# A change to a kernel

A Trainium2 kernel in Tile. Each change is traced through the code before it is run; then its result is given, and at the end why.

## The inputs

From the reference program:

~~~python
D_MODEL = 1024
BATCH = 1
SEQ = 512
DEPTH = 1
CHUNK = 64
D_MIX = D_MODEL
D_A = D_MIX // 2
D_B = D_MIX - D_A
H_A = 8
DH_A = D_A // H_A
H_B = 8
DH_B = D_B // H_B
SGU_BLOCK = 128
Q_BLOCK = 128
D_FF = 2816
N_SUB = 3
OFF_Z_A = 0
OFF_Q = 2 * D_A
OFF_K = OFF_Q + D_B
OFF_V = OFF_K + D_B
OFF_F = OFF_V + D_B
N_IN = OFF_F + H_B
EPS = 1e-6
NEG_INF = -1e30
kernel_name = 'hybrid_sgu_fox_macaron_block'
_first_inputs = setup_inputs
_narrow_inputs = setup_inputs
_drawn_inputs = setup_inputs
def setup_inputs(seed: int = 0) -> dict:
    key = jax.random.key(seed)
    ks = jax.random.split(key, 20)
    f32 = jnp.float32
    n = lambda k, shape, s: jax.random.normal(k, shape, f32) * s
    return {
        'x': n(ks[0], (BATCH, SEQ, D_MODEL), 1.0),
        'c': n(ks[1], (BATCH, D_MODEL), 1.0),
        'w_ada': n(ks[2], (DEPTH, D_MODEL, N_SUB * 3 * D_MODEL), 0.1 * D_MODEL ** -0.5),
        'b_ada': n(ks[3], (DEPTH, N_SUB * 3 * D_MODEL), 0.01),
        'norm_pre_g': 1.0 + n(ks[4], (DEPTH, N_SUB, D_MODEL), 0.02),
        'norm_post_g': 1.0 + n(ks[5], (DEPTH, N_SUB, D_MODEL), 0.02),
        'ffn_w_gate': n(ks[6], (DEPTH, 2, D_MODEL, D_FF), D_MODEL ** -0.5),
        'ffn_w_up': n(ks[7], (DEPTH, 2, D_MODEL, D_FF), D_MODEL ** -0.5),
        'ffn_w_down': n(ks[8], (DEPTH, 2, D_FF, D_MODEL), D_FF ** -0.5),
        'w_in': n(ks[9], (DEPTH, D_MODEL, N_IN), D_MODEL ** -0.5),
        'sgu_ln_g': 1.0 + n(ks[10], (DEPTH, D_A), 0.02),
        'sgu_ln_b': n(ks[11], (DEPTH, D_A), 0.02),
        'sgu_w': n(ks[12], (DEPTH, H_A, SGU_BLOCK, SGU_BLOCK), SGU_BLOCK ** -0.5),
        'sgu_b': 1.0 + n(ks[13], (DEPTH, H_A, SGU_BLOCK), 0.02),
        'fox_b_f': 2.0 + n(ks[14], (DEPTH, H_B), 0.5),
        'gnorm_a_g': 1.0 + n(ks[15], (DEPTH, D_A), 0.02),
        'gnorm_b_g': 1.0 + n(ks[16], (DEPTH, D_B), 0.02),
        'w_out': n(ks[17], (DEPTH, D_MIX, D_MODEL), D_MIX ** -0.5),
    }
def setup_inputs(seed=0):
    import zlib
    import numpy as np
    out = dict(_first_inputs(seed))
    spreads = {}
    factors = {'norm_post_g': 2.973,
     'sgu_ln_g': 8.0,
     'sgu_ln_b': 8.0,
     'sgu_b': 7.465,
     'gnorm_a_g': 5.815,
     'gnorm_b_g': 5.674}
    for name, (base, spread) in spreads.items():
        noise = np.random.default_rng([zlib.crc32(name.encode()), seed]).standard_normal(out[name].shape)
        drawn = base * np.exp(spread * noise) if base else spread * noise
        out[name] = __import__('jax').numpy.asarray(drawn.astype(out[name].dtype))
    for name, factor in factors.items():
        out[name] = (out[name] * factor).astype(out[name].dtype)
    return out
def setup_inputs(seed=0):
    out = dict(_narrow_inputs(seed))
    wider = {'sgu_ln_g': 6.95, 'sgu_ln_b': 6.8, 'sgu_b': 6.5, 'gnorm_a_g': 4.9, 'gnorm_b_g': 4.91}
    for name, times in wider.items():
        mean = out[name].mean()
        out[name] = (mean + times * (out[name] - mean)).astype(out[name].dtype)
    return out
def setup_inputs(seed=0):
    import zlib
    import numpy as np
    out = dict(_drawn_inputs(seed))
    spreads = {}
    factors = {}
    for name, (base, spread) in spreads.items():
        noise = np.random.default_rng([zlib.crc32(name.encode()), seed]).standard_normal(out[name].shape)
        drawn = base * np.exp(spread * noise) if base else spread * noise
        out[name] = __import__('jax').numpy.asarray(drawn.astype(out[name].dtype))
    for name, factor in factors.items():
        out[name] = (out[name] * factor).astype(out[name].dtype)
    return out
~~~

## The kernel

This version passes the check below.

~~~python
from contextlib import ExitStack
import numpy as np
import concourse.bass as bass
import concourse.tile as tile
from concourse import mybir
from concourse._compat import with_exitstack
F32 = mybir.dt.float32
F32R = mybir.dt.float32r
BF16 = mybir.dt.bfloat16
I32 = mybir.dt.int32
AF = mybir.ActivationFunctionType
ALU = mybir.AluOpType
AX = mybir.AxisListType
P = 128
D = 1024
KT = D // P
T = 512
TT = T // P
HT = T // 2
FF = 2816
NF = FF // P
GROUPS = (range(0, 7), range(7, 14), range(14, 22))
NH = 8
DH = 64
NVF = NH * (DH + 1)
EPS = 1e-6
AHEAD = 2
LAG = 1
MM = 1 / 2400
FILL = (1.5, 1.7, 1.5, 1.4)
NDVE = 4
FIRST_K = {
    0: [(0, (0, 1))],
    1: [(0, (1, 2))],
    2: [(0, (2, 3))],
    3: [(0, (3, 4)), (1, (0, 4))],
    4: [(0, (4, 5)), (1, (4, 5))],
    5: [(0, (5, 6)), (1, (5, 6)), (2, (0, 6))],
    6: [(0, (6, 7)), (1, (6, 7)), (2, (6, 7))],
    7: [(0, (7, 8)), (1, (7, 8)), (2, (7, 8))],
}
WSLOT = 1040
GSLOT = 1024
HALVES = (slice(0, HT), slice(HT, T))
ALL = slice(0, T)
C_GPRE, C_GPOST, C_BADA, C_C, C_GA, C_GB, C_BS = 0, 24, 48, 120, 128, 132, 136
NCOL = 144
@with_exitstack
def kernel_body(ctx: ExitStack, tc: tile.TileContext, a: dict, out: bass.AP):
    nc = tc.nc
    PSUM = bass.MemoryType.PSUM
    cst = ctx.enter_context(tc.tile_pool(name="cst", bufs=1))
    xp = ctx.enter_context(tc.tile_pool(name="xp", bufs=4))
    hp_ = ctx.enter_context(tc.tile_pool(name="hp", bufs=8))
    yp_ = ctx.enter_context(tc.tile_pool(name="yp", bufs=4))
    wp = ctx.enter_context(tc.tile_pool(name="wp", bufs=8))
    rp = ctx.enter_context(tc.tile_pool(name="rp", bufs=2))
    t2p = ctx.enter_context(tc.tile_pool(name="t2p", bufs=4))
    c1p = ctx.enter_context(tc.tile_pool(name="c1p", bufs=1))
    smp = ctx.enter_context(tc.tile_pool(name="smp", bufs=2))
    ps_mm = ctx.enter_context(tc.tile_pool(name="ps_mm", bufs=6, space=PSUM))
    ps_ax = ctx.enter_context(tc.tile_pool(name="ps_ax", bufs=2, space=PSUM))
    def xtile(shape, dt, name):
        return xp.tile(shape, dt, tag="x", name=name)
    def htile(shape, dt, name):
        return hp_.tile(shape, dt, tag="h", name=name)
    def ytl(shape, dt, name):
        return yp_.tile(shape, dt, tag="y", name=name)
    def wtile(shape, dt, name):
        return wp.tile(shape, dt, tag="w", name=name)
    def t2(name, dt=F32):
        return t2p.tile([P, T], dt, tag="t2", name=name)
    def c1(name, dt=F32):
        return c1p.tile([P, HT], dt, tag="c1", name=name, bufs=5)
    def psmm(name):
        return ps_mm.tile([P, T], F32, tag="mm", name=name)
    def psax(name):
        return ps_ax.tile([P, T], F32, tag="ax", name=name)
    cols = cst.tile([P, NCOL], F32, name="cols")
    nc.sync.dma_start(cols, a["cols"])
    k128 = cst.tile([P, 3 * P], F32, name="k128")
    nc.sync.dma_start(k128, a["k128"])
    ident, fold, ones_d = (k128[:, i * P : (i + 1) * P] for i in range(3))
    eps_col = cst.tile([P, 1], F32, name="eps_col")
    nc.vector.memset(eps_col, EPS)
    x = []
    for k in range(KT):
        xk = cst.tile([P, T], F32, name=f"x{k}", tag=f"x{k}")
        nc.sync.dma_start(xk, a["xT"][:, k, :])
        x.append(xk)
    one_col = cst.tile([P, 1], F32, name="one_col")
    nc.vector.memset(one_col, 1.0)
    side = []
    def beside(gen):
        th = [gen, 0.0]
        side.append(th)
        return th
    def tick(us):
        for th in list(side):
            th[1] += us
            while th[1] > 0:
                step = next(th[0], None)
                if step is None:
                    side.remove(th)
                    break
                th[1] -= step
    def finish_side(th):
        for _ in th[0]:
            pass
        if th in side:
            side.remove(th)
    loads = []
    def expect(src, width):
        loads.append((src, width))
    arrived = []
    def load_next():
        if loads:
            src, width = loads.pop(0)
            raw = rp.tile([P, 2 * WSLOT], F32, tag="raw", name="raw")
            nc.sync.dma_start(raw[:, :width], src)
            arrived.append(raw)
    class Pair:
        def __init__(self, n):
            self.n, self.raw, self.u, self.done = n, arrived.pop(0), [None, None], 0
        def hi(self, j, alloc=None):
            w = [P, 2, WSLOT] if alloc is None else [P, 2, D]
            self.u[j] = (alloc or wtile)(w, F32R, "wu")
            nc.scalar.copy(self.u[j][:, 0, : self.n], self.raw[:, j * self.n : (j + 1) * self.n])
        def lo(self, j, eng=None):
            u, n = self.u[j], self.n
            (eng or nc.vector).tensor_sub(u[:, 1, :n], self.raw[:, j * n : (j + 1) * n], u[:, 0, :n].bitcast(F32))
            self.done += 1
            if self.done == 2:
                load_next()
    def pair(n, eng=None, alloc=None):
        p = Pair(n)
        for j in range(2):
            p.hi(j, alloc)
            p.lo(j, eng)
        return p.u
    def mm3(ps, lh, ll, rh, rl, start, stop):
        nc.tensor.matmul(ps, lhsT=lh, rhs=rh, start=start, stop=False)
        nc.tensor.matmul(ps, lhsT=lh, rhs=rl, start=False, stop=False)
        nc.tensor.matmul(ps, lhsT=ll, rhs=rh, start=False, stop=stop)
        return 3 * ps.shape[-1] * MM
    def rsqrt_col(dst, ms, shape, tag, scale=1.0):
        m, w, q, r = (smp.tile(shape, F32, tag=f"{tag}{i}", name=f"rs{i}") for i in range(4))
        nc.vector.tensor_scalar(m, ms, scale, EPS, op0=ALU.mult, op1=ALU.add)
        nc.vector.tensor_scalar(w.bitcast(I32), m.bitcast(I32), -0.5, float(0x5F3759DF), op0=ALU.mult, op1=ALU.add)
        nc.vector.tensor_mul(q, w, w)
        nc.vector.tensor_mul(q, q, m)
        nc.vector.tensor_scalar(r, q, 0.37551878, -1.2521337, op0=ALU.mult, op1=ALU.add)
        nc.vector.tensor_mul(q, q, r)
        nc.vector.scalar_tensor_tensor(w, q, 1.8766152, w, op0=ALU.add, op1=ALU.mult)
        nc.vector.scalar_tensor_tensor(q, w, -0.5, w, op0=ALU.mult, op1=ALU.mult)
        nc.vector.tensor_mul(q, q, m)
        nc.vector.scalar_tensor_tensor(dst, q, 1.5, w, op0=ALU.add, op1=ALU.mult)
    def rsqrt_row(ms, scale=1.0, gap=()):
        r = c1p.tile([P, HT], F32, tag="rstd", name="rstd", bufs=2)
        w, q = c1("rsw"), c1("rsq")
        nc.scalar.activation(w, ms, AF.Abs_reciprocal_sqrt, bias=eps_col, scale=scale)
        for g in gap:
            g()
        nc.vector.scalar_tensor_tensor(q, w, -0.5 * scale, w, op0=ALU.mult, op1=ALU.mult)
        nc.vector.scalar_tensor_tensor(q, ms, EPS / scale, q, op0=ALU.add, op1=ALU.mult)
        nc.vector.scalar_tensor_tensor(r, q, 1.5, w, op0=ALU.add, op1=ALU.mult)
        return r
    class SumSq:
        def __init__(self):
            self.acc = c1p.tile([P, HT], F32, tag="ssum", name="ssum", bufs=2)
            self.first = True
        def add(self, src):
            if self.first:
                nc.scalar.activation(self.acc, src, AF.Square)
                self.first = False
            else:
                sq = c1("sq")
                nc.scalar.activation(sq, src, AF.Square)
                nc.gpsimd.tensor_add(self.acc, self.acc, sq)
    sc = cst.tile([P, KT], F32, name="sc")
    nc.scalar.activation(sc, cols[:, C_C : C_C + KT], AF.Silu)
    mod = cst.tile([P, 9 * KT], F32, name="mod")
    G1 = [cst.tile([P, KT], F32, name=f"G1_{i}") for i in range(3)]
    G2 = [cst.tile([P, KT], F32, name=f"G2_{i}") for i in range(3)]
    def mod_load(kt):
        raws = []
        for i in range(2):
            raw = htile([P, 2, KT // 2, P], F32, "mraw0")
            src = a["w_ada"][0:2, kt, :, i * D // 2 : (i + 1) * D // 2]
            nc.sync.dma_start(raw, src.rearrange("j p (k n) -> p j k n", n=P))
            raws.append(raw)
        return raws
    def mod_first(kt, raws):
        work = ytl([P, 4, 2, P], F32, "mwork")
        acc = work[:, 0]
        for k in range(KT):
            src, by = raws[k // 4][:, :, k % 4, :], sc[:, k : k + 1]
            if k == 0:
                nc.vector.tensor_scalar(acc, src, by, None, op0=ALU.mult)
            elif k < NDVE:
                nc.vector.scalar_tensor_tensor(acc, src, by, acc, op0=ALU.mult, op1=ALU.add)
            else:
                pr = work[:, 1 + (k - NDVE) % 3]
                nc.scalar.activation(pr, src, AF.Copy, scale=by)
                if k > NDVE:
                    nc.gpsimd.tensor_add(pr, pr, work[:, 1 + (k - NDVE - 1) % 3])
                if k == KT - 1:
                    nc.gpsimd.tensor_add(acc, acc, pr)
        return acc
    def mod_sum(kt, acc):
        ps = psax("ps_mod")
        for j in range(2):
            nc.tensor.matmul(ps[:, j : j + 1], lhsT=acc[:, j], rhs=one_col, start=True, stop=True)
        for j in range(2):
            m = j * KT + kt
            nc.vector.tensor_add(mod[:, m : m + 1], ps[:, j : j + 1], cols[:, C_BADA + m : C_BADA + m + 1])
        mod_scale(0, slice(kt, kt + 1))
    red = {}
    def mod_load_late(j, kt, spare):
        raw = htile([P, D], F32, "mrawh") if spare else rp.tile([P, D], F32, tag="mraw", name="mraw", bufs=1)
        nc.sync.dma_start(raw, a["w_ada"][j, kt])
        return j, kt, raw
    def mod_late(j, kt, raw):
        rv = raw.rearrange("p (k n) -> p k n", k=KT)
        acc = c1p.tile([P, P], F32, tag="macc", name="macc", bufs=2)
        nc.vector.tensor_scalar(acc, rv[:, 0, :], sc[:, 0:1], None, op0=ALU.mult)
        for k in range(1, KT):
            yield 1
            nc.vector.scalar_tensor_tensor(acc, rv[:, k, :], sc[:, k : k + 1], acc, op0=ALU.mult, op1=ALU.add)
        yield 1
        tr = c1p.tile([P, P], F32, tag="mtr", name="mtr", bufs=2)
        nc.vector.transpose(tr, acc)
        yield 1
        if kt == 0:
            red[j] = smp.tile([P, 4 * KT], F32, tag="mred", name="mred")
        nc.vector.reduce_sum(red[j][:, 4 * kt : 4 * kt + 4], tr.rearrange("p (b r) -> p b r", r=32), axis=AX.X)
    def mod_fold(j):
        ps = psax("ps_mod")
        nc.tensor.matmul(ps[:, : 4 * KT], lhsT=fold, rhs=red[j], start=True, stop=True)
        for b in range(4):
            q = slice(32 * b, 32 * b + 32)
            src = ps[q, : 4 * KT].rearrange("p (t b) -> p t b", b=4)[:, :, b]
            nc.vector.tensor_add(mod[q, j * KT : (j + 1) * KT], src, cols[q, C_BADA + j * KT : C_BADA + (j + 1) * KT])
        if j % 3 == 2:
            mod_gate(j // 3)
        elif j % 3 == 1:
            mod_scale(j // 3, slice(0, KT))
    def mod_scale(i, ks):
        j = (3 * i + 1) * KT
        nc.vector.scalar_tensor_tensor(
            G1[i][:, ks], mod[:, j + ks.start : j + ks.stop], 1.0, cols[:, C_GPRE + i * KT + ks.start : C_GPRE + i * KT + ks.stop],
            op0=ALU.add, op1=ALU.mult)
    def mod_gate(i):
        j = (3 * i + 2) * KT
        nc.vector.scalar_tensor_tensor(
            G2[i], mod[:, j : j + KT], 1.0, cols[:, C_GPOST + i * KT : C_GPOST + (i + 1) * KT], op0=ALU.add, op1=ALU.mult)
        if i != 1:
            nc.vector.tensor_scalar(G2[i], G2[i], 0.5, None, op0=ALU.mult)
    xm = [None] * KT
    def shift(i, k):
        return mod[:, 3 * i * KT + k : 3 * i * KT + k + 1]
    def row_rstd(ssum, scale=1.0, gap=()):
        ps = psax("ps_stat")
        nc.tensor.matmul(ps[:, :HT], lhsT=ones_d, rhs=ssum, start=True, stop=True)
        return rsqrt_row(ps[:, :HT], scale, gap)
    def finish(i, cs, ysl, ss, gaps=((), ())):
        yield 1.0
        r = row_rstd(ss.acc, 1.0, gaps[0])
        yield 2.0
        ss2 = SumSq()
        z = [None] * KT
        for k in range(KT + 1):
            if k < KT:
                z[k] = c1("z")
                nc.vector.scalar_tensor_tensor(z[k], ysl(k, cs), G2[i][:, k : k + 1], r, op0=ALU.mult, op1=ALU.mult)
            if k:
                xs = x[k - 1][:, cs]
                nc.vector.tensor_add(xs, xs, z[k - 1])
                ss2.add(xs)
                yield 0.85
        yield 1.0
        r = row_rstd(ss2.acc, 1.0, gaps[1])
        yield 1.6
        yield from modulate(i + 1, cs, r)
    def modulate(i, cs, rstd):
        t = [None] * KT
        for k in range(KT + 2):
            if k < KT:
                if cs.start == 0 and k % 2 == 0:
                    xmt = xtile([P, 2, 2, T], F32R, f"xm{k}")
                    xm[k], xm[k + 1] = xmt[:, 0], xmt[:, 1]
                t[k] = c1("xt")
                nc.vector.scalar_tensor_tensor(t[k], x[k][:, cs], G1[i][:, k : k + 1], rstd, op0=ALU.mult, op1=ALU.mult)
                nc.scalar.activation(xm[k][:, 0, cs], t[k], AF.Identity, bias=shift(i, k))
            if k >= 2:
                nc.vector.scalar_tensor_tensor(xm[k - 2][:, 1, cs], t[k - 2], shift(i, k - 2),
                                               xm[k - 2][:, 0, cs].bitcast(F32), op0=ALU.add, op1=ALU.subtract)
                yield 0.9
    def finish_last(cs, ysl, ss):
        yield 1.0
        r = row_rstd(ss.acc)
        yield 2.0
        z = [None] * KT
        for k in range(KT + 1):
            if k < KT:
                z[k] = c1("z")
                nc.vector.scalar_tensor_tensor(z[k], ysl(k, cs), G2[2][:, k : k + 1], r, op0=ALU.mult, op1=ALU.mult)
            if k:
                xs = x[k - 1][:, cs]
                nc.vector.tensor_add(xs, xs, z[k - 1])
                nc.sync.dma_start(out[:, k - 1, cs], xs)
                yield 0.8
    def ffn(s, i, nskew, begun, units, behind, hook, half_done):
        h = [None] * NF
        ytile = {}
        def ysl(m, cs):
            return ytile[m // 2][:, m % 2, cs]
        def gate_up(f, cs, mods=lambda: None):
            n = cs.stop - cs.start
            if f in begun:
                pg, pu = begun.pop(f)
            else:
                pg, pu = psmm("pg"), psmm("pu")
                for ps, u in zip((pg, pu), units[f]):
                    for k in range(KT):
                        c = slice(k * P, (k + 1) * P)
                        w = mm3(ps[:, :n], u[:, 0, c], u[:, 1, c], xm[k][:, 0, cs], xm[k][:, 1, cs], k == 0, k == KT - 1)
                        if k % 4 == 3:
                            tick(4 * w)
            if h[f] is None:
                h[f] = htile([P, 2, T], F32R, f"h{f}")
            sg = t2("sg")[:, :n]
            nc.scalar.activation(sg, pg[:, :n], AF.Silu)
            nc.vector.tensor_mul(sg, sg, pu[:, :n])
            nc.scalar.copy(h[f][:, 0, cs], sg)
            mods()
            nc.vector.tensor_sub(h[f][:, 1, cs], sg, h[f][:, 0, cs].bitcast(F32))
        order = [o for o in ffn_order() if o[0] not in units]
        def ahead():
            if order:
                key, n = order.pop(0)
                units[key] = pair(n)
        if begun:
            ahead()
        for g, fs in enumerate(GROUPS):
            fs = list(fs)
            sk = fs[:nskew] if g == 0 else []
            for cs in HALVES if sk else ():
                for f in sk:
                    gate_up(f, cs)
                    if cs.start:
                        units.pop(f)
                        ahead()
                    else:
                        hook(f)
                if cs.start == 0:
                    finish_side(behind)
            for f in fs[len(sk):]:
                last, early = f == fs[-1], f in begun
                gate_up(f, ALL, (lambda: None) if last or early else (lambda: between(2 if g < 2 else 1, g < 2)))
                units.pop(f)
                ahead()
                if last:
                    between(2 if g < 2 else 1, g < 2)
            nk = len(fs)
            final = g == len(GROUPS) - 1
            for cs in HALVES if final else (ALL,):
                n = cs.stop - cs.start
                ss = SumSq() if final else None
                for m in range(KT):
                    u = units[g, m // 2 * 2][m % 2]
                    ps = psmm("pd")
                    for kk, f in enumerate(fs):
                        c = slice(kk * P, (kk + 1) * P)
                        w = mm3(ps[:, :n], u[:, 0, c], u[:, 1, c], h[f][:, 0, cs], h[f][:, 1, cs], kk == 0, kk == nk - 1)
                        if kk % 4 == 3:
                            tick(4 * w)
                    if g == 0:
                        if m % 2 == 0:
                            ytile[m // 2] = ytl([P, 2, T], F32, f"y{m // 2}")
                        nc.scalar.copy(ysl(m, cs), ps)
                    else:
                        nc.vector.tensor_add(ysl(m, cs), ysl(m, cs), ps[:, :n])
                    if final:
                        ss.add(ysl(m, cs))
                        if i == 0 and cs.start:
                            hook(m)
                        elif i == 0 and m % 2 == 1:
                            between(1)
                    else:
                        if m % 2 == 1:
                            ahead()
                            between(2, g == 0 or m < KT - 1)
                if final:
                    half_done(cs, ysl, ss)
    def ffn_order():
        for g, fs in enumerate(GROUPS):
            for f in fs:
                yield f, D
            for m in range(0, KT, 2):
                yield (g, m), len(fs) * P
    def expect_ffn(s):
        for key, n in ffn_order():
            expect(a["wgu"][s, key] if isinstance(key, int) else a[f"wd{key[0]}"][s, key[1] // 2], 2 * n)
    expect_ffn(0)
    for i in range(2):
        expect(a["wvf"][i], 4 * NVF)
    for j in range(2):
        for i in range(2):
            expect(a["wz"][j, i], 4 * T)
    expect(a["wqk"][0], 2 * D)
    expect(a["wsT"], NH * P)
    expect(a["trisel"], T + NH)
    for hp in range(1, NH // 2):
        expect(a["wqk"][hp], 2 * D)
    for j in range(2):
        for i in range(2):
            expect(a["wo"][j, i], 4 * T)
    expect_ffn(1)
    ctx.enter_context(tc.manual_schedule())
    m0 = []
    for k in range(4):
        m0.append(mod_load(k))
        if k in (0, 2):
            load_next()
    first = {}
    ss0 = t2("ss0")
    for k in range(KT):
        sq = ss0 if k == 0 else t2("sq0")
        nc.scalar.activation(sq, x[k], AF.Square)
        if k:
            nc.vector.tensor_add(ss0, ss0, sq)
    ps0 = psax("ps_stat")
    nc.tensor.matmul(ps0, lhsT=ones_d, rhs=ss0, start=True, stop=True)
    acc0 = {0: mod_first(0, m0[0])}
    rs0 = [rsqrt_row(ps0[:, cs]) for cs in HALVES]
    pend = {}
    def first_matmuls(k):
        for f, (k0, k1) in FIRST_K[k]:
            if f not in pend:
                pend[f] = psmm("pg"), psmm("pu")
            for kk in range(k0, k1):
                for ps, u in zip(pend[f], first[f]):
                    c = slice(kk * P, (kk + 1) * P)
                    mm3(ps, u[:, 0, c], u[:, 1, c], xm[kk][:, 0, :], xm[kk][:, 1, :], kk == 0, kk == KT - 1)
    for k in range(KT):
        if k % 4 == 0:
            xr = wtile([P, 4, T], F32, "xr")
        for r, cs in zip(rs0, HALVES):
            nc.vector.tensor_mul(xr[:, k % 4, cs], x[k][:, cs], r)
        if k in (0, 3, 5):
            f = len(first)
            first[f] = pair(D, nc.gpsimd if f == 2 else None)
        if k + 4 < KT:
            m0.append(mod_load(k + 4))
        if k + 1 < KT:
            acc0[k + 1] = mod_first(k + 1, m0[k + 1])
        mod_sum(k, acc0[k])
        if k % 2 == 0:
            xmt = xtile([P, 2, 2, T], F32R, f"xm{k}")
        xm[k] = xmt[:, k % 2]
        g = G1[0][:, k : k + 1]
        t = t2("xt0")
        nc.scalar.activation(xm[k][:, 0, :], xr[:, k % 4, :], AF.Identity, scale=g, bias=shift(0, k))
        nc.scalar.activation(t, xr[:, k % 4, :], AF.Identity, scale=g, bias=shift(0, k))
        nc.vector.tensor_sub(xm[k][:, 1, :], t, xm[k][:, 0, :].bitcast(F32))
        if k:
            first_matmuls(k - 1)
    first_matmuls(KT - 1)
    late = [(j, kt) for j in (2, 4, 3, 5, 7, 6, 8) for kt in range(KT)]
    held, folds = [], []
    def between(n, spare=False):
        while folds and folds[0][1] >= LAG:
            mod_fold(folds.pop(0)[0])
        for f in folds:
            f[1] += 1
        if n and late and not held:
            held.append(mod_load_late(*late.pop(0), False))
        now, held[:n] = held[:n], []
        gens = [mod_late(*t) for t in now]
        while any([next(g, 0) for g in gens]):
            pass
        folds.extend([j, 0] for j, kt, raw in now if kt == KT - 1)
        while late and len(held) < 1 + spare:
            held.append(mod_load_late(*late.pop(0), len(held) == 1))
    pv = [None] * 4
    def mix_hi(j):
        if j % 2 == 0:
            pv[j // 2] = Pair(2 * NVF if j < 4 else 2 * T)
        pv[j // 2].hi(j % 2)
    def mix_lo(j, eng=None):
        pv[j // 2].lo(j % 2, eng)
    def first_hook(m):
        if m < 4:
            mix_hi(m)
        elif m < 6:
            mix_lo(m - 2, nc.gpsimd)
        else:
            mix_hi(m - 2)
    chain = []
    def first_half_done(cs, ysl, ss):
        if cs.start == 0:
            gaps = (), (lambda: mix_lo(0), lambda: mix_lo(1))
        else:
            gaps = (lambda: mix_lo(4),), (lambda: mix_lo(5),)
        chain.append(beside(finish(0, cs, ysl, ss, gaps)))
    ffn(0, 0, 0, pend, {f: None for f in pend}, None, first_hook, first_half_done)
    kb16 = cst.tile([P, 2 * P], BF16, name="kb16")
    nc.sync.dma_start(kb16, a["kb16"])
    id16, msk16 = kb16[:, 0:P], kb16[:, P : 2 * P]
    fb = cst.tile([P, NH], F32, name="fb")
    nc.sync.dma_start(fb, a["rows"][0:1, 2 * T : 2 * T + NH].partition_broadcast(P))
    vaug = [None] * TT
    flog = cst.tile([P, TT, NH], F32, name="flog")
    vt, ut = [None] * 2, [None] * 2
    def vsl(tt):
        return vt[tt // 2][:, tt % 2, :]
    def usl(tt):
        return ut[tt // 2][:, tt % 2, :]
    def do_vf(tt, wvf):
        ts_ = slice(tt * P, (tt + 1) * P)
        hw = NVF // 2
        vaug[tt] = htile([P, NH, 2 * DH], F32R, f"va{tt}")
        for hf in range(2):
            ps = psmm("pvf")
            for k in range(KT):
                w = wvf[k // 2]
                o = (k % 2) * NVF + hf * hw
                c = slice(o, o + hw)
                t = mm3(ps[:, :hw], xm[k][:, 0, ts_], xm[k][:, 1, ts_], w[:, 0, c], w[:, 1, c], k == 0, k == KT - 1)
                if k % 4 == 3:
                    tick(4 * t)
            src = ps[:, :hw].rearrange("p (h e) -> p h e", e=DH + 1)
            for par in range(2):
                dst = vaug[tt][:, 4 * hf + par : 4 * hf + 4 : 2, :]
                hi, lo = (dst[:, :, 0:DH], dst[:, :, DH:]) if par == 0 else (dst[:, :, DH:], dst[:, :, 0:DH])
                sv = src[:, par::2, 0:DH]
                nc.scalar.copy(hi, sv)
                nc.vector.tensor_sub(lo, sv, hi.bitcast(F32))
            nc.vector.tensor_add(flog[:, tt, 4 * hf : 4 * hf + 4], src[:, :, DH], fb[:, 4 * hf : 4 * hf + 4])
    def zmm(wz, tt):
        ps = psmm("pz")
        ts_ = slice(tt * P, (tt + 1) * P)
        for k in range(KT):
            w = wz[k // 2]
            c = slice((k % 2) * T, (k % 2 + 1) * T)
            t = mm3(ps, xm[k][:, 0, ts_], xm[k][:, 1, ts_], w[:, 0, c], w[:, 1, c], k == 0, k == KT - 1)
            if k % 2 == 1:
                tick(2 * t)
        return ps
    def do_zu(tt, wz):
        ps = zmm(wz, tt)
        if tt % 2 == 0:
            ut[tt // 2] = htile([P, 2, T], F32, f"u{tt // 2}")
        nc.scalar.activation(usl(tt), ps, AF.Gelu_apprx_tanh)
    def spread(n, done, us):
        p = Pair(n)
        done.extend([p.u])
        for j in range(2):
            p.hi(j)
            p.lo(j)
            yield us
    finish_side(chain[0])
    mix_hi(6)
    mix_hi(7)
    mix_lo(6, nc.gpsimd)
    mix_lo(7, nc.gpsimd)
    wvf = pv[0].u + pv[1].u
    wzu = pv[2].u + pv[3].u
    for tt in (0, 1):
        do_vf(tt, wvf)
    for tt in (0, 1):
        do_zu(tt, wzu)
    finish_side(chain[1])
    for tt in (2, 3):
        do_vf(tt, wvf)
    lnr = ytl([P, 2, T], F32, "lnr")
    nc.sync.dma_start(lnr[:, 0, :], a["rows"][0:1, 0:T].partition_broadcast(P))
    nc.sync.dma_start(lnr[:, 1, :], a["rows"][0:1, T : 2 * T].partition_broadcast(P))
    got = []
    def zv_weights():
        for i in range(2):
            yield from spread(2 * T, got, 2.3)
    th = beside(zv_weights())
    for tt in (2, 3):
        do_zu(tt, wzu)
    finish_side(th)
    wzv = got[0] + got[1]
    wsh = ytl([P, NH, P], F32R, "wsh")
    wsl = ytl([P, NH, P], F32R, "wsl")
    tri = t2("tri", F32R)
    sel = cst.tile([P, NH], F32R, name="sel")
    wqk = {}
    def mixer_weights():
        yield 2.0
        p = Pair(D)
        wqk[0] = p.u
        for j in range(2):
            p.hi(j)
            p.lo(j)
            yield 2.5
        wsr = arrived.pop(0)
        wsv = wsr[:, : NH * P].rearrange("p (h i) -> p h i", h=NH)
        nc.gpsimd.memset(wsv[64:128, :, 0:64], 0.0)
        nc.scalar.copy(wsh, wsv)
        nc.gpsimd.tensor_sub(wsl, wsv, wsh.bitcast(F32))
        load_next()
        yield 5.0
        traw = arrived.pop(0)
        nc.scalar.copy(tri, traw[:, 0:T])
        nc.scalar.copy(sel, traw[:, T : T + NH])
        load_next()
        yield 0.1
    vsplit = []
    def norm_v(j):
        if not vsplit:
            vsplit.extend(wtile([P, TT, T], F32R, n) for n in ("vh", "vl"))
        vh, vl = vsplit
        r = smp.tile([P, 2], F32, tag="vr", name="vr")
        rsqrt_col(r, ag[j][:, :, 1], [P, 2], "vrs")
        yield 2.0
        for i in range(2):
            v = vsl(2 * j + i)
            nc.vector.tensor_scalar(v, v, ag[j][:, i, 0:1], r[:, i : i + 1], op0=ALU.subtract, op1=ALU.mult)
            nc.gpsimd.tensor_mul(v, v, lnr[:, 0, :])
            nc.gpsimd.tensor_add(v, v, lnr[:, 1, :])
        yield 3.0
        for i in range(2):
            v, tt = vsl(2 * j + i), 2 * j + i
            nc.scalar.copy(vh[:, tt, :], v)
            nc.vector.tensor_sub(vl[:, tt, :], v, vh[:, tt, :].bitcast(F32))
            yield 2.6
    while folds:
        mod_fold(folds.pop(0)[0])
    thw = beside(mixer_weights())
    ag, norms = [None] * 2, []
    for tt in range(TT):
        ps = zmm(wzv, tt)
        if tt % 2 == 0:
            vt[tt // 2] = htile([P, 2, T], F32, f"vt{tt // 2}")
            ag[tt // 2] = smp.tile([P, 2, 2], F32, tag="ag", name="ag")
        nc.scalar.activation(vsl(tt), ps, AF.Gelu_apprx_tanh)
        st = smp.tile([P, 6], F32, tag="bn", name="bn")
        nc.vector.bn_stats(st, vsl(tt))
        nc.vector.bn_aggr(ag[tt // 2][:, tt % 2, :], st)
        if tt % 2 == 1:
            norms.append(beside(norm_v(tt // 2)))
    finish_side(thw)
    cum = cst.tile([P, T], F32R, name="cum")
    def gates():
        fv = flog.rearrange("p t h -> p (t h)")
        fab = smp.tile([P, TT * NH], F32, tag="fab", name="fab", bufs=1)
        nc.vector.scalar_tensor_tensor(fab, fv, -1.0, fv, op0=ALU.mult, op1=ALU.max)
        nc.scalar.activation(fab, fab, AF.Exp, scale=-1.0)
        nc.scalar.activation(fab, fab, AF.Ln, bias=one_col)
        yield 3.0
        nc.vector.scalar_tensor_tensor(fv, fv, 0.0, fab, op0=ALU.min, op1=ALU.subtract)
        lf = smp.tile([P, TT, 2, NH], F32R, tag="lf", name="lf", bufs=1)
        nc.scalar.copy(lf[:, :, 0, :], flog)
        nc.vector.tensor_sub(lf[:, :, 1, :], flog, lf[:, :, 0, :].bitcast(F32))
        nc.gpsimd.memset(cum.bitcast(F32), 0.0)
        yield 3.0
        psc = psax("psc")
        for tt in range(TT):
            nc.tensor.matmul(psc[0 : 2 * NH, tt * P :], lhsT=lf[:, tt].rearrange("p a h -> p (a h)"),
                             rhs=tri[:, : T - tt * P], start=tt == 0, stop=tt == TT - 1)
        nc.scalar.copy(cum[0:16], psc[0:16])
        nc.vector.tensor_sub(cum[32:48], psc[0:16], cum[0:16].bitcast(F32))
        yield 0.1
    qk = []
    wo = {}
    def project_qk(hp):
        d = wtile([P, 2, 2, T], F32R, f"qk{hp}")
        qk.append((d[:, 0], d[:, 1]))
        last = hp == NH // 2 - 1
        for i, scale in enumerate((0.125, 1.0)):
            w = wqk[hp][i]
            ps = psmm("pqk")
            for k in range(KT):
                c = slice(k * P, (k + 1) * P)
                t = mm3(ps, w[:, 0, c], w[:, 1, c], xm[k][:, 0, :], xm[k][:, 1, :], k == 0, k == KT - 1)
                if last and i == 1 and k % 2 == 1:
                    if k % 4 == 1:
                        p = Pair(D)
                        wo[0, k // 4] = p.u
                    p.hi(k // 2 % 2, xtile)
                    p.lo(k // 2 % 2, nc.gpsimd)
                yield t
            nc.scalar.activation(d[:, i, 0, :], ps, AF.Copy, scale=scale)
            nc.vector.scalar_tensor_tensor(d[:, i, 1, :], ps, scale, d[:, i, 0, :].bitcast(F32), op0=ALU.mult, op1=ALU.subtract)
        if hp + 1 < NH // 2:
            wqk[hp + 1] = pair(D, nc.gpsimd)
    def scores(h, qb):
        q, k_ = qk[h // 2]
        rows = slice(h % 2 * DH, (h % 2 + 1) * DH)
        nk = (qb + 1) * P
        n = max(nk, 2 * P)
        qs = slice(qb * P, (qb + 1) * P)
        ps = psmm("ps_s")
        t = mm3(ps[:, :n], q[rows, 0, qs], q[rows, 1, qs], k_[rows, 0, :n], k_[rows, 1, :n], True, False)
        nc.tensor.matmul(ps[:, :n], lhsT=sel[:, h : h + 1].broadcast_to([P, P]), rhs=cum[:, :n], start=False, stop=False)
        nc.tensor.matmul(ps[:, qs], lhsT=id16, rhs=msk16, start=False, stop=True)
        nmx = smp.tile([P, 1], F32, tag="nmx", name="nmx", bufs=4)
        nc.vector.tensor_reduce(nmx, ps[:, :nk], axis=AX.X, op=ALU.max, negate=True)
        p = t2("p")
        den = smp.tile([P, 1], F32, tag="den", name="den", bufs=4)
        nc.scalar.activation(p[:, :nk], ps[:, :nk], AF.Exp, bias=nmx, accum_out=den)
        tick(t * 4 / 3)
        return p, den
    def normalise(qb, p, den):
        nk = (qb + 1) * P
        nc.vector.reciprocal(den, den)
        nc.vector.tensor_scalar(p[:, :nk], p[:, :nk], den, None, op0=ALU.mult)
    COLS = [{}, {}]
    for c in range(2):
        for kb in range(2 * c + 2):
            for qb in range(max(kb, 2 * c), 2 * c + 2):
                COLS[c][kb, qb] = len(COLS[c])
    pt = {}
    def transpose_p(h, qb, p):
        c = qb // 2
        nb = len(COLS[c])
        if c == 0:
            if (h // 2, 0) not in pt:
                pt[h // 2, 0] = wtile([P, 2, 2, nb, P], F32R, "pta")
            t = pt[h // 2, 0][:, h % 2]
        else:
            if (h, 1) not in pt:
                pt[h, 1] = wtile([P, 2, nb, P], F32R, "ptb")
            t = pt[h, 1]
        ps = psax("ps_t")
        for kb in range(qb + 1):
            ks = slice(kb * P, (kb + 1) * P)
            nc.tensor.transpose(ps[:, ks], p[:, ks], ident)
        first_col = COLS[c][0, qb]
        pv_ = ps[:, : (qb + 1) * P].rearrange("p (b q) -> p b q", q=P)
        runs = [(0, qb + 1)] if qb % 2 == 0 else [(0, qb), (qb, qb + 1)]
        for b0, b1 in runs:
            c0 = COLS[c][b0, qb]
            cols_ = slice(c0, c0 + 2 * (b1 - b0) - 1, 2)
            nc.scalar.copy(t[:, 0, cols_, :], pv_[:, b0:b1, :])
            nc.vector.tensor_sub(t[:, 1, cols_, :], pv_[:, b0:b1, :], t[:, 0, cols_, :].bitcast(F32))
        tick((qb + 1) * 0.107)
    ypt = [None] * 2
    ssb = [None, None]
    def ypl(hp):
        return ypt[hp // 2][:, hp % 2, :]
    def values(hp, c):
        cs = HALVES[c]
        if hp % 2 == 0 and c == 0:
            ypt[hp // 2] = ytl([P, 2, T], F32, f"yp{hp // 2}")
        for h in (2 * hp, 2 * hp + 1):
            t = pt[hp, 0][:, h % 2] if c == 0 else pt[h, 1]
            rows = slice(h % 2 * DH, (h % 2 + 1) * DH)
            other = slice((1 - h % 2) * DH, (2 - h % 2) * DH)
            ps = psmm("ps_y")
            for kb in range(2 * c + 2):
                q0 = max(kb, 2 * c)
                c0, n = COLS[c][kb, q0], 2 * c + 2 - q0
                for j in range(2):
                    nc.tensor.matmul(ps[:, (q0 - 2 * c) * P : HT], lhsT=vaug[kb][:, h, :], rhs=t[:, j, c0 : c0 + n, :],
                                     start=kb == 0 and j == 0, stop=kb == 2 * c + 1 and j == 1)
            yo = c1("yo")
            nc.scalar.copy(yo[rows], ps[other, :HT])
            nc.vector.tensor_add(ypl(hp)[rows, cs], ps[rows, :HT], yo[rows])
        tick((2 * c + 1.5) * 0.43)
        if hp == 0:
            ssb[c] = c1p.tile([P, HT], F32, tag="ssum", name="ssb", bufs=2)
            nc.scalar.activation(ssb[c], ypl(hp)[:, cs], AF.Square)
        else:
            sq = c1("sqb")
            nc.scalar.activation(sq, ypl(hp)[:, cs], AF.Square)
            (nc.gpsimd if hp < NH // 2 - 1 else nc.vector).tensor_add(ssb[c], ssb[c], sq)
    ya = []
    ra = smp.tile([P, TT], F32, tag="ra", name="ra", bufs=1)
    def spatial():
        vh, vl = vsplit
        for h in range(NH):
            hs = slice(h * DH, (h + 1) * DH)
            ps = psmm("pgt")
            t = mm3(ps[:, :HT], wsh[:, h, :], wsl[:, h, :], vh[:, :, hs], vl[:, :, hs], True, True)
            for j in range(2):
                uv = ut[j][:, :, hs]
                g = ps[:, j * P : (j + 1) * P].rearrange("p (n c) -> p n c", n=2)
                nc.vector.scalar_tensor_tensor(uv, g, cols[:, C_BS + h : C_BS + h + 1], uv, op0=ALU.add, op1=ALU.mult)
            yield t
    def spatial_norm():
        sa = smp.tile([P, TT], F32, tag="sa", name="sa", bufs=1)
        for tt in range(TT):
            nc.scalar.activation(t2("sqa"), usl(tt), AF.Square, accum_out=sa[:, tt : tt + 1])
            yield 1.5
        rsqrt_col(ra, sa, [P, TT], "ars", 1.0 / 512)
        yield 2.5
        for tt in range(TT):
            nc.vector.tensor_scalar(usl(tt), usl(tt), ra[:, tt : tt + 1], None, op0=ALU.mult)
            yield 1.5
    def spatial_turn():
        finish_side(thn)
        for ct in range(4):
            ps = psmm("pyt")
            for tt in range(TT):
                nc.tensor.transpose(ps[:, tt * P : (tt + 1) * P], usl(tt)[:, ct * P : (ct + 1) * P], ident)
            y_ = htile([P, 2, T], F32R, f"ya{ct}")
            gcol = cols[:, C_GA + ct : C_GA + ct + 1]
            nc.scalar.activation(y_[:, 0, :], ps, AF.Identity, scale=gcol)
            nc.vector.scalar_tensor_tensor(y_[:, 1, :], ps, gcol, y_[:, 0, :].bitcast(F32), op0=ALU.mult, op1=ALU.subtract)
            ya.append(y_)
            yield 0.43
    yt = [[None] * 2, [None] * 2]
    yb = [None] * 2
    def ysl2(m, cs):
        return yt[0 if cs.start == 0 else 1][m // 4][:, m % 4, :]
    def out_mm(ps, m, j, c, start, stop):
        w = wo[j, m // 4][m % 4 // 2]
        for k in range(4):
            o = slice((m % 2) * T + k * P, (m % 2) * T + (k + 1) * P)
            s = ya[k][:, :, HALVES[c]] if j == 0 else yb[c][k]
            t = mm3(ps, w[:, 0, o], w[:, 1, o], s[:, 0], s[:, 1], start and k == 0, stop and k == 3)
        return 4 * t
    def out_first(ss):
        for m in range(KT):
            if m % 2 == 0:
                ps = ps_mm.tile([P, 2, HT], F32, tag="mm", name="po")
            t = out_mm(ps[:, m % 2], m, 0, 0, True, True)
            if m % 4 == 0:
                yt[0][m // 4] = ytl([P, 4, HT], F32, f"ya{m // 4}")
            if m % 2 == 1:
                nc.scalar.copy(yt[0][m // 4][:, m % 4 - 1 : m % 4 + 1, :], ps)
            yield t
        finish_side(chain[2])
        for m in range(KT):
            ps = psmm("po")
            t = out_mm(ps[:, :HT], m, 1, 0, True, True)
            nc.vector.tensor_add(ysl2(m, HALVES[0]), ysl2(m, HALVES[0]), ps[:, :HT])
            ss.add(ysl2(m, HALVES[0]))
            yield t
    def norm_b(c):
        cs = HALVES[c]
        if c == 0:
            d = wtile([P, NH // 2, 2, HT], F32R, "yba")
            yb[c] = [d[:, hp] for hp in range(NH // 2)]
        else:
            ds = [htile([P, 2, 2, HT], F32R, "ybb") for _ in range(2)]
            yb[c] = [ds[hp // 2][:, hp % 2] for hp in range(NH // 2)]
        yield 0.8
        r = row_rstd(ssb[c], 2.0)
        yield 2.0
        for hp in range(NH // 2):
            t = c1("ybt")
            nc.vector.scalar_tensor_tensor(t, ypl(hp)[:, cs], cols[:, C_GB + hp : C_GB + hp + 1], r, op0=ALU.mult, op1=ALU.mult)
            nc.scalar.copy(yb[c][hp][:, 0], t)
            nc.vector.tensor_sub(yb[c][hp][:, 1], t, yb[c][hp][:, 0].bitcast(F32))
            yield 1.0
    def wo_weights():
        for i in range(2):
            p = Pair(D)
            wo[1, i] = p.u
            for j in range(2):
                p.hi(j)
                p.lo(j, nc.gpsimd)
                yield 3.0
    th = beside(gates())
    for t in project_qk(0):
        tick(t)
    finish_side(th)
    for n in norms:
        finish_side(n)
    for t in spatial():
        tick(t)
    thn = beside(spatial_norm())
    fill, owed = iter(()), 0.0
    def run_fill(us):
        nonlocal owed
        owed += us
        while owed > 0:
            t = next(fill, None)
            if t is None:
                owed = 0.0
                break
            tick(t)
            owed -= t
    def chained(*gens):
        for g in gens:
            yield from g
    order = []
    for hp in range(NH // 2):
        order += [(2 * hp + e, 2 * c + b) for c in range(2) for b in range(2) for e in range(2)]
    done = {}
    sso = SumSq()
    for i in range(len(order) + AHEAD):
        if i < len(order):
            h, qb = order[i]
            if i % 8 == 0:
                for t in fill:
                    tick(t)
                hp = h // 2
                if hp == 0:
                    fill, share = project_qk(1), FILL[0]
                elif hp == 1:
                    fill, share = chained(project_qk(2), spatial_turn()), FILL[1]
                elif hp == 2:
                    fill, share = project_qk(3), FILL[2]
                else:
                    fill, share = out_first(sso), FILL[3]
                    beside(wo_weights())
            p, den = scores(h, qb)
            run_fill(share / 2)
            normalise(qb, p, den)
            done[i] = h, qb, p
        if i >= AHEAD:
            h, qb, p = done.pop(i - AHEAD)
            transpose_p(h, qb, p)
            run_fill(share / 2)
            if h % 2 == 1 and qb % 2 == 1:
                values(h // 2, qb // 2)
                if h == NH - 1:
                    chain.append(beside(norm_b(qb // 2)))
    for t in fill:
        tick(t)
    nxt = []
    def next_pair():
        nxt.append(Pair(D))
    def half_gaps(f, j):
        return (lambda: nxt[f].lo(j),)
    th = beside(finish(1, HALVES[0], ysl2, sso))
    next_pair()
    for j in range(2):
        nxt[0].hi(j)
        nxt[0].lo(j, nc.gpsimd)
    next_pair()
    po = []
    for m in range(KT):
        if m % 2 == 0:
            po.append(ps_mm.tile([P, 2, HT], F32, tag="mm", name="po"))
        tick(out_mm(po[m // 2][:, m % 2], m, 0, 1, m % 2 == 0, False))
        if m in (1, 3):
            nxt[1].hi(m // 2)
        if m == 5:
            nxt[1].lo(0, nc.gpsimd)
    finish_side(chain[3])
    ss = SumSq()
    for m in range(KT):
        t = out_mm(po[m // 2][:, m % 2], m, 1, 1, False, m % 2 == 1)
        tick(t)
        if m % 4 == 0:
            yt[1][m // 4] = ytl([P, 4, HT], F32, f"yb{m // 4}")
        if m % 2 == 1:
            nc.scalar.copy(yt[1][m // 4][:, m % 4 - 1 : m % 4 + 1, :], po[m // 2])
            for e in (m - 1, m):
                ss.add(ysl2(e, HALVES[1]))
        if m == 1:
            nxt[1].lo(1, nc.gpsimd)
        if m == 3:
            next_pair()
        if m in (3, 5):
            nxt[2].hi(m // 2 - 1)
    finish_side(th)
    last = beside(finish(1, HALVES[1], ysl2, ss, (half_gaps(2, 0), half_gaps(2, 1))))
    def second_hook(f):
        if f == 0:
            next_pair()
            units2[3] = nxt[3].u
            for j in range(2):
                nxt[3].hi(j)
                nxt[3].lo(j, nc.gpsimd)
    units2 = {f: p.u for f, p in enumerate(nxt)}
    units2[3] = None
    def second_half_done(cs, ysl, ss):
        th = beside(finish_last(cs, ysl, ss))
        if cs.start:
            finish_side(th)
    ffn(1, 2, 4, {}, units2, last, second_hook, second_half_done)
def _layout(inp):
    f = np.ascontiguousarray
    g = {k: np.asarray(v) for k, v in inp.items()}
    o = {}
    o["xT"] = f(g["x"][0].T.reshape(KT, P, T).transpose(1, 0, 2))
    col = np.empty((P, NCOL), np.float32)
    col[:, C_GPRE : C_GPRE + 24] = g["norm_pre_g"][0].reshape(24, P).T
    col[:, C_GPOST : C_GPOST + 24] = g["norm_post_g"][0].reshape(24, P).T
    col[:, C_BADA : C_BADA + 72] = g["b_ada"][0].reshape(72, P).T
    col[:, C_C : C_C + 8] = g["c"][0].reshape(8, P).T
    col[:, C_GA : C_GA + 4] = g["gnorm_a_g"][0].reshape(4, P).T
    col[:, C_GB : C_GB + 4] = g["gnorm_b_g"][0].reshape(4, P).T
    col[:, C_BS : C_BS + 8] = g["sgu_b"][0].T
    o["cols"] = col
    o["w_ada"] = f(g["w_ada"][0].reshape(KT, P, 9, KT, P).transpose(2, 3, 1, 0, 4).reshape(9, KT, P, D))
    wg = g["ffn_w_gate"][0].reshape(2, KT, P, NF, P).transpose(0, 3, 2, 1, 4).reshape(2, NF, P, D)
    wu = g["ffn_w_up"][0].reshape(2, KT, P, NF, P).transpose(0, 3, 2, 1, 4).reshape(2, NF, P, D)
    o["wgu"] = np.concatenate([wg, wu], axis=-1)
    wd = g["ffn_w_down"][0].reshape(2, NF, P, 4, 2, P)
    for i, fs in enumerate(GROUPS):
        o[f"wd{i}"] = f(wd[:, fs.start : fs.stop].transpose(0, 3, 2, 4, 1, 5).reshape(2, 4, P, 2 * len(fs) * P))
    w = g["w_in"][0]
    wz = w[:, :D].reshape(2, 4, P, 2, T)
    o["wz"] = f(wz.transpose(3, 0, 2, 1, 4).reshape(2, 2, P, 4 * T))
    wqk = w[:, D : 2 * D].reshape(KT, P, 2, 4, P)
    o["wqk"] = f(wqk.transpose(3, 1, 2, 0, 4).reshape(4, P, 2 * D))
    wv = w[:, 2 * D : 2 * D + 512].reshape(D, NH, DH)
    wf = w[:, 2 * D + 512 :].reshape(D, NH, 1)
    wvf = np.concatenate([wv, wf], axis=2).reshape(2, 4, P, NVF)
    o["wvf"] = f(wvf.transpose(0, 2, 1, 3).reshape(2, P, 4 * NVF))
    wo = g["w_out"][0].reshape(2, 4, P, 2, 4, P)
    o["wo"] = f(wo.transpose(0, 3, 2, 4, 1, 5).reshape(2, 2, P, 4 * T))
    o["wsT"] = f(g["sgu_w"][0].transpose(2, 0, 1).reshape(P, NH * P))
    o["rows"] = np.concatenate([g["sgu_ln_g"][0], g["sgu_ln_b"][0], g["fox_b_f"][0]])[None, :]
    return o
def _constants():
    import ml_dtypes
    k128 = np.zeros((P, 3 * P), np.float32)
    i = np.arange(P)
    k128[:, :P] = np.eye(P)
    k128[:, P : 2 * P] = i[:, None] % 32 == i[None, :] % 32
    k128[:, 2 * P : 3 * P] = 1.0 / D
    trisel = np.zeros((P, T + NH), np.float32)
    trisel[:, :T] = i[:, None] <= np.arange(T)[None, :]
    for h in range(NH):
        for r in (h, 8 + h, 32 + h, 40 + h):
            trisel[r, T + h] = -1.0
    kb16 = np.zeros((P, 2 * P), ml_dtypes.bfloat16)
    kb16[:, :P] = np.eye(P)
    kb16[:, P:] = np.where(i[None, :] > i[:, None], -1e30, 0.0)
    return {"k128": k128, "trisel": trisel, "kb16": kb16}
def kernel(**inputs):
    import concourse.bacc as bacc
    from concourse.bass_utils import run_bass_kernel_spmd
    nc = bacc.Bacc("TRN2", target_bir_lowering=False, num_devices=1)
    arrays = {**_layout(inputs), **_constants()}
    aps = {
        n: nc.dram_tensor(n, v.shape, mybir.dt.from_np(v.dtype), kind="ExternalInput").ap() for n, v in arrays.items()
    }
    out = nc.dram_tensor("outT", (P, KT, T), F32, kind="ExternalOutput").ap()
    with tile.TileContext(nc) as tc:
        kernel_body(tc, aps, out)
    r = run_bass_kernel_spmd(nc, [arrays], core_ids=[0])
    o = r.results[0]["outT"]
    return np.ascontiguousarray(o.transpose(1, 0, 2).reshape(D, T).T)[None]
~~~

## The check

Each version is built for the chip and then run in the instruction-level simulator with its race detector on. The run must end, and the outputs must be finite and agree with the reference within bounds. A version can fail by a data race, a semaphore race, a deadlock, NaN or inf, wrong values, a read of memory that it has not written, or a refusal by the build. The simulator fills memory that was never written with NaN and refuses most reads of bytes that still belong to an earlier tile. Tile gives a tile its slot at its first write; tiles of one tag take their slots in the order in which the code first writes them, while other ready work may be reordered; a deadlock over slots is found when the kernel is built. The race detector takes semaphore waits and drains, with what follows from them, as order. Queue order serves between TensorE's matmuls and transposes, except in the row-tile case below; on another engine it does not order a compute instruction's write after an earlier compute instruction's read, whatever the distance. It also counts as data races, when nothing orders them, two engines on one PSUM bank and 32-partition quadrant, reads included; two matmuls from different row tiles of one tiling mode into one bank and quadrant; and two Pool instructions in which different Q7 cores both read or both write the same 16 partitions, the cores being counted from each operand's start partition. A wait on an engine's compute instruction covers its earlier compute instructions. Most reads of SBUF or PSUM bytes last written under another tensor's name are refused, padding included.

## Change 1, to the kernel above

~~~diff
--- before.py
+++ after.py
@@ -169,14 +169,14 @@
         def __init__(self):
             self.acc = c1p.tile([P, HT], F32, tag="ssum", name="ssum", bufs=2)
             self.first = True
-        def add(self, src):
+        def add(self, src, eng=nc.gpsimd):
             if self.first:
                 nc.scalar.activation(self.acc, src, AF.Square)
                 self.first = False
             else:
                 sq = c1("sq")
                 nc.scalar.activation(sq, src, AF.Square)
-                nc.gpsimd.tensor_add(self.acc, self.acc, sq)
+                eng.tensor_add(self.acc, self.acc, sq)
     sc = cst.tile([P, KT], F32, name="sc")
     nc.scalar.activation(sc, cols[:, C_C : C_C + KT], AF.Silu)
     mod = cst.tile([P, 9 * KT], F32, name="mod")
@@ -264,7 +264,7 @@
         nc.tensor.matmul(ps[:, :HT], lhsT=ones_d, rhs=ssum, start=True, stop=True)
         return rsqrt_row(ps[:, :HT], scale, gap)
     def finish(i, cs, ysl, ss, gaps=((), ())):
-        yield 1.0
+        yield 1.3
         r = row_rstd(ss.acc, 1.0, gaps[0])
         yield 2.0
         ss2 = SumSq()
@@ -276,7 +276,7 @@
             if k:
                 xs = x[k - 1][:, cs]
                 nc.vector.tensor_add(xs, xs, z[k - 1])
-                ss2.add(xs)
+                ss2.add(xs, nc.vector if k == KT else nc.gpsimd)
                 yield 0.85
         yield 1.0
         r = row_rstd(ss2.acc, 1.0, gaps[1])
@@ -297,7 +297,7 @@
                                                xm[k - 2][:, 0, cs].bitcast(F32), op0=ALU.add, op1=ALU.subtract)
                 yield 0.9
     def finish_last(cs, ysl, ss):
-        yield 1.0
+        yield 1.3
         r = row_rstd(ss.acc)
         yield 2.0
         z = [None] * KT
@@ -382,10 +382,10 @@
                     else:
                         nc.vector.tensor_add(ysl(m, cs), ysl(m, cs), ps[:, :n])
                     if final:
-                        ss.add(ysl(m, cs))
+                        ss.add(ysl(m, cs), nc.vector if m == KT - 1 else nc.gpsimd)
                         if i == 0 and cs.start:
                             hook(m)
-                        elif i == 0 and m % 2 == 1:
+                        elif i == 0 and m in (1, 3):
                             between(1)
                     else:
                         if m % 2 == 1:
@@ -561,14 +561,18 @@
             p.lo(j)
             yield us
     finish_side(chain[0])
-    mix_hi(6)
-    mix_hi(7)
-    mix_lo(6, nc.gpsimd)
-    mix_lo(7, nc.gpsimd)
+    def last_z_weights():
+        yield 3.0
+        for j in (6, 7):
+            mix_hi(j)
+            mix_lo(j, nc.gpsimd)
+            yield 2.3
+    th = beside(last_z_weights())
     wvf = pv[0].u + pv[1].u
-    wzu = pv[2].u + pv[3].u
     for tt in (0, 1):
         do_vf(tt, wvf)
+    finish_side(th)
+    wzu = pv[2].u + pv[3].u
     for tt in (0, 1):
         do_zu(tt, wzu)
     finish_side(chain[1])
~~~

### Trace

1. Hunks in order.
 (a) `SumSq.add` gains `eng=nc.gpsimd`, and its accumulate becomes `eng.tensor_add(self.acc, self.acc, sq)`. Tags "ssum" and "c1"; shapes [128, 256].
 (b) `finish` first yields 1.3 instead of 1.0: pacing only.
 (c) `ss2.add(xs, nc.vector if k == KT else nc.gpsimd)`: the last accumulate of `ss2` goes to VectorE.
 (d) `finish_last` yields 1.3: pacing only.
 (e) In the final group of `ffn`, the m = 7 accumulate goes to VectorE, and `between(1)` is called for `m in (1, 3)` instead of m = 1, 3, 5, 7. This touches `late`, `held`, `folds`, `red`, `mod`, and tags "mraw" and "mred".
 (f) `mix_hi/mix_lo` of 6 and 7 move into the side generator `last_z_weights`; `wzu` is formed after `finish_side(th)`. Tags "w" and "raw".

2. Hunk (a): does the default `nc.gpsimd` exist at definition? `nc = tc.nc` opens `kernel_body`, before the class body runs, so it does. The operands `acc` and `sq` are SBUF float32 tiles starting at partition 0, legal for VectorE. The two SBUF inputs share a start quadrant, so the hang the Trainium skill describes for inputs in different quadrants does not apply.

3. Hunks (c) and (e), engine swap: is the VectorE add at k = 8 ordered after the Pool add at k = 7? Both write `self.acc`, a Tile tile, so the dependency is tracked and a wait generated. The reader, `matmul(ps[:, :HT], lhsT=ones_d, rhs=ssum, ...)`, depends on the last writer. `self.first` is false by then, since k = 1 or m = 0 took the Square branch. Closed.

4. Hunk (f): do the raw tiles come out in the right order? `mix_hi(6)` runs `Pair(2 * T)`, which pops the next entry of `arrived`. That entry was requested when `pv[1]` reached `done == 2`, through `mix_lo(2)` and `mix_lo(3)` at hooks m = 4 and 5. `pv[2]` had already been popped by `mix_hi(4)` at hook m = 6. So `pv[3]` receives the fourth wvf/wz raw, as before.
 Does `wzu` read `pv[3].u` too early? The line `finish_side(th)` precedes `wzu = pv[2].u + pv[3].u` and exhausts the generator, so both entries exist.
 `pv[2]`'s lo halves come from the gaps of `chain[1]`. These could lag behind `do_zu`, but the tiles are shared and the lo write needs tracing before the matmul reads it. `chain[1]` was registered when the second half of the FFN ended, so it is ticked through `finish_side(chain[0])`'s aftermath: `do_vf` for two tiles ticks 2 × 2 × 8 × 3 × 260/2400 = 10.4 us. Its gaps sit after yield 1.3 and after 1.3 + 2.0 + 8 × 0.85 + 1.0 = 11.1 us.

5. The last figure in step 4 needs care: `gaps[1]`, which is `mix_lo(5)`, runs inside the second `row_rstd`, due once the accumulated ticks exceed 11.1 us. Ticks begin with th[1] = 0 at registration, and only `do_vf` precedes `do_zu`, giving 10.4 us. `zmm` reads `w = wz[k // 2]`, and index 1 (`pv[2].u[1]`) is first used at k = 2. Before that, k = 1 issues `tick(2 * t)` with t = 3 × 512/2400 = 0.64, adding 1.28 us for a total of 11.68. That exceeds 11.1, so the generator resumes, and `mix_lo(5)` is traced before k = 2 reads it. `mix_lo(4)` ran long before. Closed, with a thin margin of about 0.6 us.

6. Hunk (e), the dropped calls: are all 56 entries of `late` consumed before their readers? `late` runs over j = 2, 4, 3, 5, 7, 6, 8 with 8 kt each. Indices 40 to 47 are (6, 0) to (6, 7), and 48 to 55 are j = 8.
 Calls in the first `ffn`, with `nskew` = 0 and `begun` = {0, 1, 2}:
 - Group 0, f = 0, 1, 2: `early`, no call. f = 3, 4, 5 and last 6: 4 calls with n = 2.
 - Group 0 down, m = 1, 3, 5, 7: 4 calls with n = 2.
 - Group 1, f = 7 to 13: 7 calls with n = 2.
 - Group 1 down: 4 calls with n = 2, the last with spare False.
 - Group 2, f = 14 to 21: 8 calls with n = 1.
 - Group 2 down, first half: formerly 4, now 2 calls with n = 1.

7. Work done by those calls. Call 1 finds `held` empty, loads one entry, reduces it, then refills to 2: 1 entry done. Calls 2 to 19 reduce 2 each: 1 + 36 = 37. A middle call, the tenth, leaves 19 done. Call 19 refills to only 1. The 8 gate/up calls bring 45. The two remaining down calls bring 47, against 49 before. In the second half `cs.start` is 256, so `hook(m)` runs and `between` does not.
 Entries 0 to 46 are reduced. Entry 47, (6, 7), sits in `held`, loaded but not reduced.

8. Does anything fold j = 6 anyway? `folds.extend([j, 0] for j, kt, raw in now if kt == KT - 1)` needs (6, 7) in `now`. It was never there, so the later `while folds: mod_fold(...)` has no entry for 6. The earlier code reduced 49, so index 47 was included and j = 6 was flushed there. `between` is called only in `ffn`, so the next call is inside `ffn(1, ...)`.

9. Who reads j = 6 before that? `finish(1, HALVES[0], ysl2, sso)` ends in `modulate(2, ...)`, which uses `bias=shift(2, k)` = `mod[:, 48 + k : 49 + k]`. `finish_side(th)` exhausts that generator before `ffn(1, ...)` begins. The writers of `mod` are `mod_sum` (columns 0 to 15) and `mod_fold(j)` (columns 8j to 8j + 7). Columns 48 to 55 have no writer before this read. Tile can only order against recorded writes, so no wait helps.

10. Other late modulations: j = 5 ends at index 31 and j = 7 at 39, so G2[1] and G1[2] are complete. j = 8 was already unfinished in the passing code and is completed by the second `ffn`'s calls, well ahead of `finish_last`.

11. Weighing: the engine swaps and the moved weights close. The dropped `between` calls leave the shift of the third sublayer unwritten when the `Identity` activation takes it as bias, on every schedule. Those columns hold the never-written fill, NaN, which would then spread through `xm`. The first thing met is the read itself, so the forecast is a read of unwritten memory, with NaN as its consequence.

Verdict before the run: it reads memory that it has not written, or goes out of bounds (chance of passing: 3 in 100).

### Result

The version read memory that it had not written, or went out of bounds.

~~~text
RuntimeError: Attempt to read data for sbuf tensor mod_114 (id: 19) accessed memory that's uninitialized
~~~

## Trying a fix

Steps 7 to 9 found it: "mod_114" is the tile `mod`, whose columns 48 to 55 lack their writer because entry 47, (6, 7), stays in `held`. A repair must reduce that entry before `while folds`; one more call, at m = 5, suffices, keeping the m = 7 drop.

~~~diff
--- before.py
+++ after.py
@@ -386,5 +386,5 @@
                         if i == 0 and cs.start:
                             hook(m)
-                        elif i == 0 and m in (1, 3):
+                        elif i == 0 and m in (1, 3, 5):
                             between(1)
                     else:
~~~

The three calls reduce entries 45, 46 and 47; the third puts j = 6 into `folds`, and the flush before the mixer writes columns 48 to 55. Entry 48 waits in `held`, so all eight j = 8 entries fall to the second `ffn`: five calls of 1, 2, 2, 2, 1, folded by the seventh, in group 0. The hidden risk is the thin margin of step 5: `mix_lo(5)` is traced at 11.68 against 11.1, thin but sufficient. Chance of passing: 90 in 100.

The patched version passed the check.

The pass confirms that entry 47 is now reduced and j = 6 flushed before its reader; the patched version was not run on a chip. The patch cures the fault by supplying the missing work, with no order added beyond it. It gives up one of the two dropped calls. The entry could also be drained elsewhere before `while folds`, or, contrary to the "must" above, after it, if j = 6 is then folded before `modulate(2, ...)` reads the shift. No run tested the thin margin of `mix_lo(5)` alone.

## Why change 1 failed

The rule comes from the check: most reads of bytes that no instruction has written are refused, an activation's read of its bias among them. Before the change, the four `between(1)` calls in the first half of the last group's down projection reduced entries 45 to 48, one more than is needed to reach entry 47, so `while folds` flushed j = 6 in time. A run on the chip would be affected too, since by the code the real shift is not computed before that read (not run).

The trace in hindsight. The forecast before the first run was right. Steps 6 and 7 decided it by counting calls and entries; steps 8 and 9 tied the missing entry to its reader. Recounted, the totals 37, 45, 47 and 49 hold, as do the 19 after the tenth call and the pacing figures 10.4, 11.1 and 11.68 us of steps 4 and 5. The patched version keeps the engine swaps and the moved weights, so its pass is consistent with their closure.

To carry over. When a change removes calls that drain a work list, count the entries drained per call, including a first call that starts with an empty prefetch list. Then check that the last entry needed before the next reader is among them.
